# A change to a kernel

A Trainium2 kernel in raw Bass. Each change is traced through the code before it is run; then its result is given, and at the end why.

## The inputs

From the reference program:

~~~python
D_MODEL = 1024
BATCH = 1
SEQ = 1024
DEPTH = 2
GRID_W = 64
CTX_LEN = 256
MIX_WIDTH = 2 * D_MODEL
S5_WIDTH = MIX_WIDTH // 2
RG_WIDTH = MIX_WIDTH - S5_WIDTH
IN_WIDTH_EVEN = 2 * S5_WIDTH + 2 * RG_WIDTH
S5_GROUP = 16
S5_GROUPS = S5_WIDTH // S5_GROUP
S5_STATE = 64
S5_CHUNK = 128
RG_HEADS = 4
RG_HEAD_DIM = RG_WIDTH // RG_HEADS
RG_C = 8.0
CONV_W = 4
ML_WIDTH = MIX_WIDTH
IN_WIDTH_ODD = 2 * ML_WIDTH
ML_HEADS = 4
ML_HEAD_DIM = ML_WIDTH // ML_HEADS
ML_QKV_BLOCK = 4
ML_CHUNK = 64
EPS = 1e-6
kernel_name = 'hybrid_s5_rglru_mlstm_prefix_dit'
~~~

The reference program's inputs, by name, type and shape:

~~~text
x: float32 [1, 1024, 1024]
c: float32 [1, 1024]
ctx: float32 [1, 256, 1024]
c_ctx: float32 [1024]
norm_g: float32 [2, 1024]
mod_w: float32 [2, 1024, 3072]
mod_b: float32 [2, 3072]
final_g: float32 [1024]
e_w_in: float32 [1, 1024, 4096]
e_w_out: float32 [1, 2048, 1024]
s5_a_re: float32 [1, 2, 64, 64]
s5_a_im: float32 [1, 2, 64, 64]
s5_log_dt: float32 [1, 2, 64]
s5_b_re: float32 [1, 2, 64, 64, 16]
s5_b_im: float32 [1, 2, 64, 64, 16]
s5_c_re: float32 [1, 2, 64, 16, 64]
s5_c_im: float32 [1, 2, 64, 16, 64]
s5_d: float32 [1, 1024]
s5_glu_w: float32 [1, 1024, 1024]
s5_glu_b: float32 [1, 1024]
rg_conv_w: float32 [1, 4, 1024]
rg_conv_b: float32 [1, 1024]
rg_wa: float32 [1, 2, 4, 256, 256]
rg_ba: float32 [1, 2, 1024]
rg_wx: float32 [1, 2, 4, 256, 256]
rg_bx: float32 [1, 2, 1024]
rg_lam: float32 [1, 2, 1024]
o_w_in: float32 [1, 1024, 4096]
o_w_out: float32 [1, 2048, 1024]
ml_conv_w: float32 [1, 4, 2048]
ml_conv_b: float32 [1, 2048]
ml_wq: float32 [1, 512, 4, 4]
ml_wk: float32 [1, 512, 4, 4]
ml_wv: float32 [1, 512, 4, 4]
ml_w_if: float32 [1, 2, 3, 2048, 8]
ml_b_if: float32 [1, 2, 8]
ml_norm_g: float32 [1, 2048]
ml_skip: float32 [1, 2048]
~~~

## The kernel

This version passes the check below. Parts that the changes do not touch are left out, as marked.

~~~python
import math
from contextlib import ExitStack
import concourse.bass as bass
import concourse.mybir as mybir
F32 = mybir.dt.float32
F32R = mybir.dt.float32r
ALU = mybir.AluOpType
ACT = mybir.ActivationFunctionType
AX = mybir.AxisListType
P = 128
BANK = 512
D = 1024
DT = D // P
CTX, LAT = 256, 1024
TOK = CTX + LAT
# ... lines 16 to 23 left out
GB = 4
NB = G // GB
# ... lines 26 to 28 left out
RH, RD = 4, 256
MW = 2048
MT = MW // P
MH, MD = 4, 512
# ... lines 33 to 76 left out
def build(nc, A, out):
    with ExitStack() as ctx:
# ... lines 79 to 86 left out
        def sem(name):
            name = lineage(name)[0]
            if name not in sems:
                sems[name] = ctx.enter_context(nc.semaphore(name))
            return sems[name]
        def past(name, n):
            return sem(name), n + lineage(name)[1]
# ... lines 94 to 97 left out
        def mm(o, lhsT, rhs, k, n):
            return nc.tensor.matmul(o, lhsT, rhs, start=(k == 0), stop=(k == n - 1))
        AR0 = -(-nc.sbuf_base // 32) * 32
        AR = sb("arena", 47520)
        ps = ctx.enter_context(nc.psum_tensor("ps", [P, 8, BANK], F32))
# ... lines 103 to 119 left out
        ones = sb("ones", 128)
# ... lines 121 to 123 left out
        W = sb("weights", 2048)
        Wv = W[:, :].rearrange("p (s k n) -> p s k n", s=2, k=DT)
# ... lines 126 to 157 left out
        xm_d = dram("ml_xm", [MT, P, TOK])
# ... lines 159 to 191 left out
        ew_out = A["e_w_out"][0].rearrange("(h k p) (m n) -> h m p k n", p=P, n=P, h=2)
        def rb(o, n):
            return at(RB + o, n)
        bn = rb(0, 2048).rearrange("p (r q h) -> p r q h", r=2, h=HC)
        cn = rb(2048, 2048).rearrange("p (h r q) -> p h r q", r=2, h=HC)
        X = rb(0, 1024).rearrange("p (s g c) -> p s g c", s=2, g=GB)
        BBsum = rb(1024, 1024).rearrange("p (h g) -> p h g", h=HC)
        CTsum = rb(10240, 1024).rearrange("p (h g) -> p h g", h=HC)
        PWEsum = rb(13824, 512).rearrange("p (k g) -> p k g", g=G)
        PWFsum = rb(5504, 640).rearrange("p (k g) -> p k g", g=G)
        Gb = [rb(2048, 1280), rb(14336, 1280)]
        Gv = [g.rearrange("p (g r k h) -> p g r k h", g=GB, r=2, h=HC) for g in Gb]
        BT = rb(4096, 2048).rearrange("p (r h g) -> p r h g", r=2, h=HC)
        CT = rb(6144, 2048).rearrange("p (r h g) -> p r h g", r=2, h=HC)
        BB = rb(8192, 2048).rearrange("p (r h g) -> p r h g", r=2, h=HC)
        Q = rb(10240, 1280).rearrange("p (k r g) -> p k r g", r=2, g=G)
        PWE = rb(11520, 1024).rearrange("p (k r g) -> p k r g", r=2, g=G)
        PWF = rb(12544, 1280).rearrange("p (k r g) -> p k r g", r=2, g=G)
        AL = rb(13824, 256).rearrange("p (v g) -> p v g", v=4)
# ... lines 211 to 215 left out
        SH, HG = NJ // RH, G // 2
        SPs = [[scanP[:, 128 * h + 64 * v:128 * h + 64 * v + 64].rearrange("p (r g) -> p r g", r=2) for v in range(2)] for h in range(2)]
        nat = rb(14336, 1280).rearrange("p (v q) -> p v q", q=64)
        Eg = rb(15616, 1024).rearrange("p (r g c) -> p r g c", r=2, g=GB)
        Ub = [W[:, o:o + 640].rearrange("p (g j) -> p g j", g=GB) for o in (0, 1408)]
# ... lines 221 to 224 left out
        y_b = y_d.rearrange("k (g h) (t j) -> (k g) t h j", h=HC, t=T)
        u_stage = at(XTo, 2 * TOK).rearrange("p (z s j) -> p z s j", z=2, s=T)
# ... lines 227 to 234 stand in the diff
        xcb = rb(2572, 2 * TOK).rearrange("p (s t) -> p s t", s=2)
        RT = rb(5132, 2 * TOK).rearrange("p (s t) -> p s t", s=2)
        IT = rb(7692, 2 * TOK).rearrange("p (s t) -> p s t", s=2)
        AT = rb(10252, 2 * TOK).rearrange("p (s t) -> p s t", s=2)
        TT = rb(12812, CV)
        HH = rb(14095, 2 * TOK).rearrange("p (s t) -> p s t", s=2)
        SG = rb(0, 2 * TOK).rearrange("p (s t) -> p s t", s=2)
        lt = scanP[:, 0:96].rearrange("p (v c) -> p v c", v=6)
        BBs = W[:, 640:896]
# ... lines 244 to 246 left out
        pg1 = rb(3840, 640)
        nident = rb(11264, P)
        Xw = [[rb(4480, 512), W[:, 896:1408]], [rb(4992, 512), rb(3328, 512)]]
        AO = rb(0, DT * TOK).rearrange("p (k t) -> p k t", k=DT)
        YT = at(YTo, DT * TOK).rearrange("p (k t) -> p k t", k=DT)
        gst0 = GW[:, 0:TOK]
        gst = rb(8704, 2 * TOK).rearrange("p (s t) -> p s t", s=2)
# ... lines 254 to 262 left out
        vtmp = rb(11392, GB * HC)[0:HC].rearrange("p (g h) -> p g h", g=GB)
# ... lines 264 to 298 left out
        ow_in = A["o_w_in"][0].rearrange("(k p) (m n) -> m p k n", p=P, n=P)
        ow_out = A["o_w_out"][0].rearrange("(h k p) (m n) -> h m p k n", p=P, n=P, h=MH)
# ... lines 301 to 307 stand in the diff
            return max([x for x in range(m) if Z_BANKS[x] == Z_BANKS[m]], default=0)
        NQ, QW, QB = 4, 2 * P, 1 + LAT // (2 * P)
# ... lines 310 to 326 left out
        def slot_done(i, *x):
            return LO * i + (SLOT_AT[x] + 1)
        def alias(name, n, o, dtype=F32):
            return over(name, n, AR0 + 4 * o, dtype)[:, :]
        SM = alias("att_small", 1424, 27152)
        YB = SM[:, 0:400].rearrange("p (d j i h) -> p d j i h", d=2, j=QB, i=NBLK)
        TB = SM[:, 400:440].rearrange("p (d h j) -> p d h j", d=2, h=MH)
        TR = SM[0:64, 440:480].rearrange("p (d h j) -> p d h j", d=2, h=MH)
# ... lines 335 to 353 left out
        Ps = (PH, PL)
        Qs = [alias(f"q_part{q}", 2048, 38816 + 2048 * q, F32R).rearrange("p (z k t) -> p z k t", z=2, k=4) for q in range(2)]
# ... lines 356 to 361 stand in the diff
        Cs, Xs = (CH, CL), (XcH, XcL)
        BDv = [A12[:, P * q:P * q + P] for q in range(2)]
# ... lines 364 to 435 left out
        def _(sp):
# ... lines 437 to 445 left out
            for s in range(2):
                sp.dma_start(Wv[:, s], ew_in[s:s + 1].rearrange("m p k n -> p (m k) n")).then_inc(sem(f"u_w{s}"), 16)
            sp.wait_ge(*past("xt_ready", 24))
            sp.dma_start(xt_d, at(XTo, DT * TOK)).then_inc(sem("xt_spilled"), 16)
            for m in range(2, DT):
                sp.wait_ge(*past("u_wh", m - 1))
                sp.wait_ge(*(past("u_wd", 2) if m < 4 else past("u_wl", m - 3)))
                sp.dma_start(Wv[:, m % 2], ew_in[m:m + 1].rearrange("m p k n -> p (m k) n")).then_inc(sem(f"u_w{m % 2}"), 16)
# ... lines 454 to 459 left out
            with sp.Fori(0, NB // 2) as i:
# ... lines 461 to 463 left out
            def branch_out(i):
                sp.wait_ge(*past("rg_bo", 2 * i + 2))
                sp.dma_start(bo_d[2 * i:2 * i + 2].rearrange("s p t -> p s t"), HH).then_inc(sem("bo_stored"), 16)
            sp.wait_ge(*past("v_mm1", NB // 2))
            for i in range(RH):
                for s in range(2):
                    sp.wait_ge(*(past(f"rg_pmm{s}", 2 * i) if i else past(f"e_mm{s}", NB // 2)))
                    sp.dma_start(Wv[:, s], ew_in[2 * i + 16 + s:2 * i + 17 + s].rearrange("m p k n -> p (m k) n")).then_inc(sem(f"rg_w{s}"), 16)
                if not i:
                    sp.wait_ge(*past("v_stored", 16 * NB))
                for s in range(2):
                    sp.wait_ge(*past(f"rg_gmm{s}", 4 * i))
# ... lines 476 to 478 left out
                for s in range(2):
                    sp.wait_ge(*past(f"rg_pmm{s}", 2 * i + 1))
                    sp.dma_start(Wv[:, s], ew_in[2 * i + 24 + s:2 * i + 25 + s].rearrange("m p k n -> p (m k) n")).then_inc(sem(f"rg_w{s}"), 16)
                    if i and s == 0:
                        branch_out(i - 1)
            def gate_weight(i, z):
                sp.wait_ge(*past(f"gs_mm{z}", 3 * i))
                sp.dma_start(Wv[:, z], ew_in[bass.ds(2 * i + 8 + z, 1)].rearrange("m p k n -> p (m k) n")).then_inc(sem(f"gs_w{z}"), 16)
            def batch_rows(b, x, name):
                sp.dma_start(Fgs[x], g_d[bass.ds(b, 1)].rearrange("b p n -> p (b n)")).then_inc(sem(name), 16)
                sp.dma_start(Fu[x], u_b[bass.ds(GB * b, GB)].rearrange("g q j -> q g j")).then_inc(sem(name), 16)
                for g in range(GB):
                    sp.dma_start(Mb[x][:, g], m_d[bass.ds(GB * b + g, 1)]).then_inc(sem(name), 16)
            def map_rows(i, z):
                for s in range(2):
                    sp.wait_ge(*past(f"f_mm{s}", 2 * i + z))
                    batch_rows(4 * i + 2 * z + s, s, f"f_in{s}")
            for s in range(2):
# ... lines 497 to 509 stand in the diff
                sp.dma_start(Wv[:, s], glu_v[s]).then_inc(sem(f"glu_w{s}"), 16)
# ... lines 511 to 518 stand in the diff
                    sp.wait_ge(*past(f"y_stored{s}", 16 * GB * min(k0 + n, NB // 2 - s)))
# ... lines 520 to 526 stand in the diff
            sp.wait_ge(*past("mod1_cols", 1))
            for s in range(2):
                sp.dma_start(GS[s], gs_d[s]).then_inc(sem(f"glu_g{s}"), 16)
            with sp.Fori(1, DT // 2) as i:
                for s in range(2):
                    sp.wait_ge(*past("glu_wl", 2 * i + (s - 1)))
                    sp.dma_start(Wv[:, s], glu_v[bass.ds(2 * i + s, 1)].rearrange("m p k n -> p (m k) n")).then_inc(sem(f"glu_w{s}"), 16)
                    sp.wait_ge(*past("glu_ao", 2 * i + (s - 1)))
                    sp.dma_start(GS[s], gs_d[bass.ds(2 * i + s, 1)].rearrange("o p t -> p (o t)")).then_inc(sem(f"glu_g{s}"), 16)
            def mix_weights(h, i):
                for s in range(2):
                    sp.dma_start(Wv[:, s], ew_out[h, bass.ds(2 * i + s, 1)].rearrange("m p k n -> p (m k) n")).then_inc(sem(f"eo_w{s}"), 16)
            sp.wait_ge(*past("glu_wl", DT))
            mix_weights(0, 0)
            for s in range(2):
# ... lines 542 to 556 stand in the diff
            sp.wait_ge(*past("eo_wl", MT))
            for s in range(2):
                sp.dma_start(Wv[:, s], ow_in[s]).then_inc(sem(f"xz_w{s}"), 16)
# ... lines 560 to 577 left out
            with sp.Fori(1, MT // 2) as i:
                for s in range(2):
                    input_weight(i, s)
            for m in range(MT):
# ... lines 582 to 584 left out
                if m == 13:
                    sp.wait_ge(*past("rows_t", 1))
# ... lines 587 to 591 left out
            def value_rows(i, k):
                sp.dma_start(Xm[:, k % 2], xm_d[bass.ds(4 * i + k, 1)].rearrange("k p t -> p (k t)")).then_inc(sem(f"xm_in{k % 2}"), 16)
# ... lines 594 to 605 left out
            def head(i, last):
                for k in (2, 3):
                    sp.wait_ge(*past("lo_mm", slot_done(i, "v", 3 * k - 4)))
                    value_rows(i, k)
                if not (isinstance(i, int) and i == 0):
# ... lines 611 to 613 left out
                if not last:
                    for k in range(2):
                        sp.wait_ge(*past("lo_mm", slot_done(i, "v", 3 * k + 8)))
                        value_rows(i + 1, k)
                after_mixed(i, 0)
                sp.wait_ge(*past("lo_mm", LO * i + LO))
# ... lines 620 to 626 left out
            for z in range(2):
                sp.wait_ge(*past(f"cq_stored{z}", 16 * MT // 2))
            sp.wait_ge(*past("xz_mm0", MT))
# ... lines 630 to 640 stand in the diff
            head(0, False)
            with sp.Fori(1, MH - 1) as i:
                head(i, False)
# ... lines 644 to 681 left out
        def _(pe):
# ... lines 683 to 686 left out
            def modulation_rows(c, first=0, end=DT):
# ... lines 688 to 693 left out
                for k in range(first, end):
                    last = mm(ps[0:2, 4 + c % 2, 0:n], csv[:, k, :], modw[c][:, k], k, DT)
# ... lines 696 to 715 left out
            for b in range(NBLK):
                last = mm(ps[:, 6, b:b + 1], sq_sum0[:, P * b:P * b + P], ones[:, 0:1], 0, 1)
# ... lines 718 to 725 left out
            for b, (o, n) in ((0, (ps[:, 5, 0:CTX], 2)), (2, (ps[:, 6], 4)), (6, (ps[:, 7], 4))):
                last = mm(o, ones[:, :], diag0[:, b:b + n].rearrange("p b c -> p (b c)"), 0, 1)
# ... lines 728 to 734 left out
            def u_product(m, k):
                for q, (a, b) in enumerate(PARTS):
                    for t0, n in SEGS:
                        last = mm(ps3[m % 2][:, t0:t0 + n], wu[m][:, a, k], hs[b][:, k, t0:t0 + n], 3 * k + q, 3 * DT)
# ... lines 739 to 748 left out
            for m in range(2, DT):
# ... lines 750 to 764 left out
                elif 4 <= m < 6:
# ... lines 766 to 769 left out
            with pe.Fori(0, NB // 2) as i:
                for s in range(2):
# ... lines 772 to 774 left out
                    for r in range(2):
                        for g in range(GB):
# ... lines 777 to 780 left out
                            mm(ps[:, r, P * g:P * g + P], X[:, s, g], ident[:, :], 0, 2)
                            last = mm(ps[:, r, P * g:P * g + P], Xw[s][r][:, P * g:P * g + P], (nident, ident)[r][:, :], 1, 2)
                    last.then_inc(sem(f"x_t{s}"), 1)
                    for g in range(GB):
                        for d in range(2):
                            rw = slice(64 * d, 64 * d + 64)
                            for r in range(2):
                                last = mm(ps[0:HC, 6 + d, P * g:P * g + P], BBv[rw, s, r, :, g],
# ... lines 789 to 800 left out
            def branch_head(i):
# ... lines 802 to 815 left out
                for u in range(4):
                    d, s = u // 2, u % 2
                    for m in range(2):
# ... lines 819 to 822 left out
                        last.then_inc(sem(f"rg_gmm{m}"), 1)
# ... lines 824 to 834 left out
            def outputs(i, z, s):
# ... lines 836 to 842 left out
                for g in range(GB):
                    o = ps[:, 2 * s + g // 2, NJ * (g % 2):NJ * (g % 2) + NJ]
                    mm(o, Mb[x][:, g], Fu[x][:, g], 0, 3)
                    for r in range(2):
                        last = mm(o, Fgv[x][:, g, r, 1:1 + T, :].rearrange("p k h -> p (k h)"), Zb[:, s, r, g], 1 + r, 3)
# ... lines 848 to 860 left out
            def modulation_columns():
                quads = ident[:, :].rearrange("p (g c) -> p g c", g=MQ)[:, :, 0:2]
                for z, x, c, n in ((0, 0, 0, 4), (0, MN, 16, 4), (1, 0, 32, 4), (1, MN, 64, 3)):
                    for t in range(2):
                        o = ps[:, 7, c:c + 4 * n].rearrange("p (g t w) -> p g t w", t=2, w=2)[:, :, t]
                        pe.wait_ge(*past("mod1_row", 2))
                        last = mm(o, mod1_rows[z][:, x + P * t:x + P * t + P], quads[:, 0:n], 0, 1)
                last.then_inc(sem("mod1_cols"), 1)
            gate_rows(0, 0, (2,))
            pe.wait_ge(*past("rg_ev0", 6 * RH))
            pe.wait_ge(*past("rg_ev1", 6 * RH))
# ... lines 872 to 884 left out
            def three_parts(o, wp, xs, k, n):
                for q, (a, b) in enumerate(PARTS):
                    for t0, w in SEGS:
                        last = mm(o[:, t0:t0 + w], wp[:, a, k], xs[b][:, k, t0:t0 + w], 3 * k + q, 3 * n)
# ... lines 889 to 893 left out
            with pe.Fori(0, DT // 2) as i:
# ... lines 895 to 907 left out
            def fold_sums(t):
                pe.wait_ge(*past("bdt_ready", t + 1))
                pe.wait_ge(*past("fold_ev", t))
                mm(ps[:, 7, P:2 * P], BDT[:, 0], BDT[:, 1], 0, 1)
                for m in range(3):
                    c = 16 * (m // 2)
                    fold = mm(ps[:, 7, c:c + 16], BDT[:, m], WIF[m][:, bass.ds(t, 1)].rearrange("p o d n -> p (o d n)"), m % 2, 2 - m // 2)
                fold.then_inc(sem("fold_mm"), 1)
            def mix(h, i, s, leaving=False, fold=None):
                xs, low = ((AOs, "ao_low"), (BOs, "bo_low"))[h]
                pe.wait_ge(*past("eo_wl", 2 * i + (DT * h + s + 1)))
# ... lines 919 to 938 left out
            with pe.Fori(1, DT // 2 - 1) as i:
                mixed_pair(0, i)
            mixed_pair(0, DT // 2 - 1, True)
            with pe.Fori(0, DT // 2) as i:
                mixed_pair(1, i)
            fold_transposes(MT - 1)
            def square_sums(k):
                for b in range(NBLK):
                    last = nc.tensor.matmul(ps[:, 0, b:b + 1], squares[:, k, P * b:P * b + P], ones[:, 0:1],
# ... lines 948 to 955 left out
            for n_, (b, o, n) in enumerate(((2, ps[:, 4], 4), (6, ps[:, 5], 4), (0, ps[:, 6, 0:CTX], 2))):
                pe.wait_ge(*past("diag_ready", n_ + 1))
                mm(o, ones[:, :], diag[:, b:b + n].rearrange("p b c -> p (b c)"), 0, 1).then_inc(sem("scale_mm"), 1)
# ... lines 959 to 961 left out
            for s in range(2):
                pe.wait_ge(*past(f"xz_split{s}", 1))
            for k in range(DT):
                pe.wait_ge(*past("ht1_low", k + 1))
                for s in range(2):
                    for q, (a, b) in enumerate(PARTS):
                        for j, (t0, n) in enumerate(XSEGS[s]):
                            last = mm(psP[s][j], WXs[s][:, a, k], HTs[b][:, k, t0:t0 + n], 3 * k + q, 3 * DT)
# ... lines 970 to 978 left out
            def mixer_input(i, s):
                m = 2 * i + s
                pe.wait_ge(*past(f"xz_split{s}", i + 1))
                pe.wait_ge(*past("xm_ev", m - 1))
                for k in range(DT):
                    for q, (a, b) in enumerate(PARTS):
                        for o, (t0, n) in zip(psP[s], XSEGS[s]):
                            last = mm(o, WXs[s][:, a, k], HTs[b][:, k, t0:t0 + n], 3 * k + q, 3 * DT)
                last.then_inc(sem(f"xz_mm{s}"), 1)
            def output_gate(m):
                s = m % 2
                o = psf[:, z_bank(m) * BANK:(z_bank(m) + 2) * BANK]
# ... lines 991 to 999 stand in the diff
                for k in range(DT):
                    if m == MT - 1 and k == 6:
                        pe.wait_ge(*past("z_ev", 14))
# ... lines 1003 to 1005 left out
                    elif m == 1 and k == 6:
                        gate_rows_spread()
                    for q, (a, b) in enumerate(PARTS):
                        for t0 in (0, BANK):
                            last = mm(o[:, t0:t0 + BANK], WXs[s][:, a, k], HTs[b][:, k, CTX + t0:CTX + t0 + BANK], 3 * k + q, 3 * DT)
# ... lines 1011 to 1023 left out
            def gate_rows_spread():
                pe.wait_ge(*past("gsel_ready", 1))
                pe.wait_ge(*past("gquad_ready", 1))
                for g in range(GQ):
                    t0 = GN * g
                    for c0 in range(0, TOK, BANK):
                        x0, x1 = max(t0, c0), min(t0 + GN, c0 + BANK)
                        if x0 < x1:
                            last = mm(psG[:, x0:x1], gsel[:, g], gquad[:, x0 - t0:x1 - t0], 0, 1)
                last.then_inc(sem("gates_spread"), 1)
            def slot(i, *x):
                c = SLOT_AT[x]
                n, i_ = (c - NLO, i) if c >= NLO else (max(m for m in range(LO) if m % NLO == c), i - 1)
                if not (c < NLO and isinstance(i, int) and i == 0):
# ... lines 1038 to 1043 left out
            def value(i, n):
                k, c = n // 3, n % 3
                if c == 0:
# ... lines 1047 to 1054 stand in the diff
                for h in range(2):
                    o = slot(i, "q", q, h)
                    for k in (2 * h, 2 * h + 1):
                        pe.wait_ge(*past("xc_low", 4 * i + (k + 1)))
                        for n, (a, b) in enumerate(PARTS):
                            last = mm(o[:, QW * (k % 2):QW * (k % 2) + QW], Cs[a][:, k], Xs[b][:, k, CTX + QW * q:CTX + QW * q + QW], n, 3)
                    last.then_inc(sem("lo_mm"), 1)
            def score(i, q, p):
# ... lines 1063 to 1065 left out
                for j in range(2):
                    I = 2 * p + j
                    for k in range(4):
                        for n, (a, b) in enumerate(PARTS):
                            last = mm(o[:, QW * j:QW * j + QW], Xs[a][:, k, P * I:P * I + P], Qs[b][:, q % 2, k], 3 * k + n, 12)
                last.then_inc(sem("lo_mm"), 1)
            def value_sums(i, q, j):
                u0 = isinstance(i, int) and i == 0 and q == 0
# ... lines 1074 to 1077 left out
                if u0 and j == 0:
                    pe.wait_ge(*past("z_ev", MT))
                if not u0:
                    pe.wait_ge(*past("h_ev", 8 * i + (2 * q + j - 1)))
                for d in range(2):
                    Is = sources(q, j, d)
                    for n, I in enumerate(Is):
                        c = PIECE_AT[q][I, d] + P * j
                        for m, (a, b) in enumerate(PARTS):
                            mm(ps[:, 2 + 2 * j + d], Ps[a][:, q % 2, c:c + P], Vs_[b][:, I], 3 * n + m, 3 * len(Is))
            def weight_sums(i, q, j):
                u0 = isinstance(i, int) and i == 0 and q == 0
                if j == 1:
                    pe.wait_ge(*past("rd_ready", 8 * i + (2 * q + 1)))
                elif not u0:
                    pe.wait_ge(*past("mx_ev", 8 * i + 2 * q))
                for d in range(2):
                    c = QW * d + P * j
                    last = mm(ps[:, 6, 2 * j + d:2 * j + d + 1], Sp[:, q % 2, c:c + P], ones[:, 0:1], 0, 1)
# ... lines 1097 to 1108 left out
            def head(i, last_head):
                value(i, 0)
                for p in range(NPR):
                    value(i, p + 1)
                    score(i, 0, p)
                    if p in (2, 4) and not (isinstance(i, int) and i == 0):
# ... lines 1115 to 1140 left out
            with pe.Fori(1, MT // 2 - 1) as i:
                mixer_input(i, 1)
                gate_sums(i - 1, 1)
                mixer_input(i + 1, 0)
                gate_sums(i, 0)
            mixer_input(MT // 2 - 1, 1)
# ... lines 1147 to 1154 stand in the diff
                        nc.tensor.transpose(ps[:, 5, 64 * j:64 * j + 64], rA[0:64, P * j:P * j + P], ident[0:64, 0:64])
                    pe.wait_ge(*past("yr_ready", 1))
# ... lines 1157 to 1163 stand in the diff
                head(i, False)
            head(MH - 1, True)
# ... lines 1166 to 1198 left out
        def _(act):
# ... lines 1200 to 1236 left out
            def u_weights_high(m):
                act.wait_ge(*past(f"u_w{m % 2}", 16 * (m // 2) + 16))
                nc.scalar.activation(wu[m][:, 0], Wv[:, m % 2], ACT.Copy).then_inc(sem("u_wh"), 1)
# ... lines 1240 to 1310 left out
            with act.Fori(0, NB // 2 - 1) as i:
# ... lines 1312 to 1323 left out
            with act.Fori(0, RH) as i:
                act.wait_ge(*past("rg_bo", 2 * i))
# ... lines 1326 to 1336 left out
                for u in range(4):
# ... lines 1338 to 1340 left out
                    for m, (dst, c0) in enumerate(((RT, C_BA), (IT, C_BX))):
                        act.wait_ge(*past(f"rg_gmm{m}", 4 * i + (u + 1)))
# ... lines 1343 to 1353 left out
            def gate_rows(i, z, js):
                if 0 in js:
                    act.wait_ge(*past(f"gs_stored{z}", 16 * i))
                first = isinstance(i, int) and i == 0 and z == 0
# ... lines 1358 to 1366 left out
            def yb(i, z, s):
                return 2 if isinstance(i, int) and 4 * i + 2 * z + s == NB - 1 else s
            def outputs_taken(i, z, s):
                act.wait_ge(*past(f"f_mm{s}", 2 * i + (z + 1)))
                x = yb(i, z, s)
                if x < 2:
                    act.wait_ge(*past(f"y_stored{s}", 2 * 16 * GB * i + 16 * GB * z))
                nc.scalar.activation(Yb[x].rearrange("p (a b) j -> p a (b j)", a=2),
                                     ps[:, 2 * s:2 * s + 2, 0:2 * NJ], ACT.Gelu_apprx_tanh).then_inc(sem(f"y_ev{s}"), 1)
# ... lines 1376 to 1379 left out
            def outputs(i, z, s):
                outputs_taken(i, z, s)
# ... lines 1382 to 1387 left out
            act.wait_ge(*past("rg_bo", 2 * RH))
# ... lines 1389 to 1399 left out
            def glu_weight_high(i, s):
                act.wait_ge(*past(f"glu_w{s}", 16 * i + 16))
                high(WPs[s][:, 0], Wv[:, s], "glu_wh")
            def outputs_high(k):
                act.wait_ge(*past(f"y_in{k // 2 if k < DT - 1 else 4}", 16))
                high(YTs[0][:, k], YF32[:, k], "y_high")
# ... lines 1406 to 1408 left out
                outputs(NB // 4 - 1, 0, s)
            act.wait_ge(*past("gs_stored0", 16))
# ... lines 1411 to 1423 stand in the diff
            for k in range(3, DT):
                outputs_high(k)
            act.wait_ge(*past("bo_stored", 16 * RH))
# ... lines 1427 to 1440 left out
            def mix_weight_high(i, s):
                act.wait_ge(*past(f"eo_w{s}", 16 * i + 16))
                high(WPs[s][:, 0], Wv[:, s], "eo_wh")
            def glu_gates(i, s):
# ... lines 1445 to 1448 left out
                act.wait_ge(*past("glu_ao", t))
# ... lines 1450 to 1459 left out
            def mixed_high(k):
                act.wait_ge(*past("glu_ao", k + 1))
# ... lines 1462 to 1485 left out
            with act.Fori(1, DT // 2 - 1) as i:
# ... lines 1487 to 1500 left out
            with act.Fori(0, DT // 2 - 1) as i:
# ... lines 1502 to 1511 left out
            def mixer_rows(m, s):
# ... lines 1513 to 1515 left out
                act.dma_start(xm_d[bass.ds(m, 1), :, 0:CTX].rearrange("o p t -> p (o t)"), xmp[:, s, 1:1 + CTX]).then_inc(sem(f"xm_stored{s}"), 16)
                act.dma_start(xm_d[bass.ds(m, 1), :, CTX:TOK].rearrange("o p t -> p (o t)"), xmp[:, s, LOFF + 1:LOFF + 1 + LAT]).then_inc(sem(f"xm_stored{s}"), 16)
# ... lines 1518 to 1527 left out
            with act.Fori(1, MT // 2) as i:
# ... lines 1529 to 1544 left out
                nc.scalar.activation(zo[:, s], psf[:, z_bank(m) * BANK:(z_bank(m) + 2) * BANK], ACT.Sigmoid).then_inc(sem("zs_ready"), 1)
# ... lines 1546 to 1557 left out
            def queries_high(i, q):
                for h in range(2):
                    act.wait_ge(*past("lo_mm", slot_done(i, "q", q, h)))
                    high(Qs[0][:, q % 2, 2 * h:2 * h + 2].rearrange("p k t -> p (k t)"), slot_bank("q", q, h), "vq_high", MD ** -0.5)
            for m in range(MT):
# ... lines 1563 to 1567 left out
                if m == 0:
# ... lines 1569 to 1574 left out
                    for n, r in enumerate((rLI, rLF)):
                        nc.scalar.activation(r[0:32], psG[64 * n:64 * n + 32], ACT.Identity, bias=BI[64 * n:64 * n + 32, :])
                        for o, x in zip(natural(r, slice(32, 64)), (psG[64 * n + 32:64 * n + 64, 0:CTX], psG[64 * n + 32:64 * n + 64, CTX:TOK])):
                            last = nc.scalar.activation(o, x, ACT.Identity, bias=BI[64 * n + 32:64 * n + 64, :])
# ... lines 1579 to 1590 stand in the diff
                elif m == 12:
                    columns_high_in(0)
                elif m == MT - 2:
                    maps_high(0)
            store_gate(MT - 1)
            def value_high(i, n):
# ... lines 1597 to 1599 left out
                act.wait_ge(*past("lo_mm", slot_done(i, "v", n)))
                high(Vs_[0][:, bs, P * k:P * k + P], slot_bank("v", n)[:, 0:w].rearrange("p (b c) -> p b c", c=P), "vq_high")
            def decays(i, q):
# ... lines 1603 to 1605 left out
                if not (isinstance(i, int) and i == 0 and q < 2):
# ... lines 1607 to 1614 left out
            def weights_high(i, q, p):
                act.wait_ge(*past("p_ready", 20 * i + (5 * q + p + 1)))
                if p == 0 and not (isinstance(i, int) and i == 0 and q < 2):
# ... lines 1618 to 1620 left out
            def head_out(i, q, j):
                act.wait_ge(*past("rd_ready", 8 * i + (2 * q + j + 1)))
                if not (isinstance(i, int) and i == 0 and q == 0):
# ... lines 1624 to 1628 left out
            def first_queries(i):
                if not (isinstance(i, int) and i == 0):
# ... lines 1631 to 1681 left out
            with act.Fori(1, MH - 1) as i:
# ... lines 1683 to 1697 left out
        def _(dve):
# ... lines 1699 to 1741 left out
            def norm(l):
                dve.wait_ge(*past(f"rms{l}", 1))
                if l == 0:
# ... lines 1745 to 1748 left out
                    for m in range(2):
                        dve.wait_ge(*past("u_wh", m + 1))
                        V.tensor_tensor(wu[m][:, 1], Wv[:, m], wu[m][:, 0].bitcast(F32), ALU.subtract).then_inc(sem("u_wd"), 1)
# ... lines 1752 to 1926 left out
            with dve.Fori(0, RH) as i:
# ... lines 1928 to 1944 left out
                dve.wait_ge(*past("rg_bo", 2 * i))
# ... lines 1946 to 1974 left out
                def recurrence(u):
                    d, s = u // 2, u % 2
                    dve.wait_ge(*past("rg_sq", 4 * i + (u + 1)))
                    if u == 0:
                        dve.wait_ge(*past("bo_stored", 16 * i))
# ... lines 1980 to 1982 left out
                    else:
# ... lines 1984 to 1989 left out
                        V.tensor_tensor(HH[:, s], HH[:, s], SG[:, s], ALU.mult).then_inc(sem("rg_bo"), 1)
# ... lines 1991 to 1995 left out
            dve.wait_ge(*past("rg_bo", 2 * RH))
# ... lines 1997 to 2012 left out
            def glu_mixed(i, s):
# ... lines 2014 to 2020 left out
                V.tensor_tensor(ao.rearrange("p k (j t) -> p (k j) t", t=T), SZ.rearrange("p (t j) -> p j t", t=T),
                                GS[s].rearrange("p (j t) -> p j t", t=T), ALU.mult).then_inc(sem("glu_ao"), 1)
# ... lines 2023 to 2028 left out
            with dve.Fori(0, DT // 2 - 1) as i:
# ... lines 2030 to 2072 left out
            with dve.Fori(1, DT // 2 - 1) as i:
# ... lines 2074 to 2083 left out
            with dve.Fori(0, DT // 2 - 1) as i:
# ... lines 2085 to 2100 left out
            with dve.Fori(0, MT // 2) as i:
# ... lines 2102 to 2123 left out
            def output_gate(m):
                s = m % 2
                dve.wait_ge(*past("zs_ready", m + 1))
                V.tensor_tensor(zo[:, s], psf[:, z_bank(m) * BANK:(z_bank(m) + 2) * BANK], zo[:, s], ALU.mult).then_inc(sem("z_ev"), 1)
            def skipped(m):
                s = m % 2
                dve.wait_ge(*past("z_ev", m + 1))
# ... lines 2131 to 2138 left out
            def gate_tile(m):
                output_gate(m)
                skipped(m)
# ... lines 2142 to 2151 left out
            gate_tile(1)
            dve.wait_ge(*past("lf_exp", 1))
            log1p(link, rA, rB, rC, rM, rests={1: lambda: gate_tile(2), 3: lambda: gate_tile(3), 8: lambda: gate_tile(4), 13: lambda: gate_tile(5)})
            link(V.tensor_scalar(rLF, rLF, 0.0, None, ALU.min))
            link(V.tensor_tensor(rLF, rLF, rM, ALU.subtract))
            V.memset(TR[:, 0, 0, 0:1], 0.0).then_inc(sem("em_free"), 1)
            link(V.tensor_tensor_scan(rC, rRes, rLF, 0.0, ALU.mult, ALU.add))
            gate_tile(6)
# ... lines 2160 to 2166 left out
            last.then_inc(sem("yr_ready"), 1)
            idl = ident[0:64, 0:64].rearrange("p (d h) -> p d h", d=2)[:, :, 0:MH].unsqueeze(3).to_broadcast([64, 2, MH, QB])
# ... lines 2169 to 2186 stand in the diff
                    nat_ = {step_of(d, b): b for b in range(QB)}
                    J0, J1 = nat_[q], nat_[q + 1]
# ... lines 2189 to 2223 left out
                    out_weights_low(k)
            def query_low(i, q, h):
                dve.wait_ge(*past("vq_high", 20 * i + EVICTED["q", q, h]))
                o, hi = (Qs[x][:, q % 2, 2 * h:2 * h + 2].rearrange("p k t -> p (k t)") for x in (1, 0))
                V.scalar_tensor_tensor(out=o, in0=slot_bank("q", q, h), scalar=MD ** -0.5, in1=hi.bitcast(F32), op0=ALU.mult, op1=ALU.subtract).then_inc(sem("vq_ev"), 1)
            for m in range(10, MT):
                if m == MT - 1:
                    for h in range(2):
                        query_low(0, 0, h)
                gate_tile(m)
                if m == 12:
                    columns_low(0)
                elif m == MT - 2:
                    maps_low(0)
            def first_queries(i, then=()):
                for q in range(2):
                    for h in range(2):
                        if q or not (isinstance(i, int) and i == 0):
# ... lines 2242 to 2259 left out
            def head(i, last_head):
                k_ = [0]
                first = isinstance(i, int) and i == 0
# ... lines 2263 to 2277 left out
                def weigh(q, p):
# ... lines 2279 to 2287 left out
                    dve.wait_ge(*past("lo_mm", slot_done(i, "s", q, p)))
# ... lines 2289 to 2397 left out
        def _(pool):
            GP = nc.gpsimd
            GP.memset(ident[:, :], 0.0).then_inc(sem("consts"), 1)
            GP.memset(ones[:, :], 1.0).then_inc(sem("consts"), 1)
# ... lines 2402 to 2405 left out
            for m in range(2, DT):
                pool.wait_ge(*past("u_wh", m + 1))
                GP.tensor_tensor(wu[m][:, 1], Wv[:, m % 2], wu[m][:, 0].bitcast(F32), ALU.subtract).then_inc(sem("u_wl"), 1)
# ... lines 2409 to 2454 left out
            pool.wait_ge(*past("rg_bo", 2 * RH))
# ... lines 2456 to 2458 left out
            pool.wait_ge(*past("bo_stored", 16 * RH))
# ... lines 2460 to 2463 left out
            pool.wait_ge(*past("glu_ao", DT - 1))
# ... lines 2465 to 2498 left out
            def input_weight(i, s):
# ... lines 2500 to 2502 left out
                GP.tensor_tensor(WXs[s][:, 0], Wv[:, s], ones[:, :].unsqueeze(1).to_broadcast([P, DT, P]), ALU.mult).then_inc(sem("w_high"), 1)
# ... lines 2504 to 2508 left out
                GP.tensor_tensor(WXs[s][:, 1], Wv[:, s], WXs[s][:, 0].bitcast(F32), ALU.subtract).then_inc(sem(f"xz_split{s}"), 1)
# ... lines 2510 to 2544 left out
            def value_weight(i, k):
                pool.wait_ge(*past("bm2", 3))
                if k >= 2:
                    pool.wait_ge(*past("lo_mm", slot_done(i, "v", 3 * k - 4)))
                elif not (isinstance(i, int) and i == 0):
                    pool.wait_ge(*past("lo_mm", slot_done(i - 1, "v", 3 * k + 8)))
                GP.tensor_tensor(BDv[k % 2].rearrange("p (b o) -> p b o", o=4), bmask2, W4[:, 2, bass.ds(4 * i + k, 1)].to_broadcast([P, 32, 4]), ALU.mult).then_inc(sem("bdv_ready"), 1)
# ... lines 2552 to 2608 left out
def kernel(**inputs):
# ... lines 2610 to 2615 left out
    for name, a in inputs.items():
        a = np.ascontiguousarray(a)
        arrays[f"in_{name}"] = a
        A[name] = nc.dram_tensor(f"in_{name}", a.shape, _mybir.dt.from_np(a.dtype), kind="ExternalInput").ap()
# ... lines 2620 to 2622 left out
~~~

## The check

Each version is built for the chip and then run in the instruction-level simulator with its race detector on. The run must end, and the outputs must be finite and agree with the reference within bounds. A version can fail by a data race, a semaphore race, a deadlock, NaN or inf, wrong values, a read of memory that it has not written, or a refusal by the build. The simulator fills memory that was never written with NaN and refuses most reads of bytes that still belong to an earlier tile. The race detector takes semaphore waits and drains, with what follows from them, as order. Queue order serves between TensorE's matmuls and transposes, except in the row-tile case below; on another engine it does not order a compute instruction's write after an earlier compute instruction's read, whatever the distance. It also counts as data races, when nothing orders them, two engines on one PSUM bank and 32-partition quadrant, reads included; two matmuls from different row tiles of one tiling mode into one bank and quadrant; and two Pool instructions in which different Q7 cores both read or both write the same 16 partitions, the cores being counted from each operand's start partition. A wait on an engine's compute instruction covers its earlier compute instructions. Most reads of SBUF or PSUM bytes last written under another tensor's name are refused, padding included.

## Change 1, to the kernel above

~~~diff
--- before.py
+++ after.py
@@ -227,8 +227,8 @@
         Fg = rb(0, 2560).rearrange("p (s n) -> p s n", s=2)
         Fgs = [Fg[:, 0], Fg[:, 1], rb(8704, 1280)]
         Fgv = [f.rearrange("p (g r k h) -> p g r k h", g=GB, r=2, h=HC) for f in Fgs]
-        Mb = [rb(o, 512).rearrange("p (g c) -> p g c", g=GB) for o in (2560, 3072, 16128)]
-        Fu = [rb(o, 640).rearrange("p (g j) -> p g j", g=GB) for o in (3584, 4224, 13312)]
+        Mb = [rb(o, 512).rearrange("p (g c) -> p g c", g=GB) for o in (2560, 3712, 16128)]
+        Fu = [rb(o, 640).rearrange("p (g j) -> p g j", g=GB) for o in (3072, 4224, 13312)]
         Zb = rb(4864, 2560).rearrange("p (s r g j) -> p s r g j", s=2, r=2, g=GB)
         Yb = [rb(o, 640).rearrange("p (g j) -> p g j", g=GB) for o in (7424, 8064, 1280)]
         xrp = rb(0, 2 * PAD).rearrange("p (s t) -> p s t", s=2)
@@ -301,7 +301,7 @@
         row = [at(28576 + 1280 * n, TOK)[0:64] for n in range(8)]
         rLI, rLF, rA, rB, rC, rM, rRes, rO = row
         gs1 = MODv[:, 1, 16:24]
-        Z_BANKS = (0, 3, 0, 3, 0, 6, 3, 0, 6, 3, 0, 3, 5, 0, 3, 5)
+        Z_BANKS = (0, 2, 0, 2, 4, 6, 0, 2, 4, 6, 0, 2, 0, 6, 2, 4)
         def z_bank(m):
             return Z_BANKS[m]
         def z_last(m):
@@ -356,6 +356,7 @@
         Xb = alias("xb_rows", 2 * LAT, 42912).rearrange("p (d t) -> p d t", d=2)
         Xm = alias("xm_tiles", 2 * TOK, 44960).rearrange("p (s t) -> p s t", s=2)
         Zt, Bt = [W[:, 1024 * q:1024 * q + 1024].rearrange("p (k t) -> p k t", k=4) for q in range(2)]
+        Xm0 = W[:, 0:TOK]
         Hb = GW[:, 0:1024].rearrange("p (j e) -> p j e", j=2)
         CR, CH, CL = [over(n, 512, GW0 + 4 * o, t)[:, :].rearrange("p (k c) -> p k c", k=4)
                       for n, o, t in (("qk_map_full", 1536, F32), ("qk_map_part0", 1024, F32R), ("qk_map_part1", 1536, F32R))]
@@ -497,13 +498,20 @@
                 sp.wait_ge(*past(f"rg_pmm{s}", 2 * RH))
             for z in range(2):
                 gate_weight(0, z)
-            branch_out(RH - 1)
             sp.wait_ge(*past("g_stored0", 16 * NB // 2))
             sp.wait_ge(*past("g_stored1", 16 * NB // 2))
-            map_rows(0, 0)
-            with sp.Fori(0, NB // 4 - 1) as i:
+            for s in range(2):
+                sp.wait_ge(*past(f"rg_gmm{s}", 4 * RH))
+            sp.wait_ge(*past("rg_bo", 2 * RH - 1))
+            batch_rows(0, 0, "f_in0")
+            gate_weight(1, 0)
+            sp.wait_ge(*past("rg_bo", 2 * RH))
+            batch_rows(1, 1, "f_in1")
+            branch_out(RH - 1)
+            for i in range(NB // 4 - 1):
                 for z in range(2):
-                    gate_weight(i + 1, z)
+                    if i or z:
+                        gate_weight(i + 1, z)
                     map_rows(i + z, 1 - z)
             def glu_weight(s):
                 sp.wait_ge(*past(f"gs_mm{s}", 12))
@@ -511,8 +519,6 @@
             glu_weight(0)
             sp.wait_ge(*past("gs_stored0", 64))
             batch_rows(NB - 2, 2, "f_in2")
-            sp.wait_ge(*past("f_mm0", NB // 2 - 1))
-            batch_rows(NB - 1, 0, "f_in3")
             sp.wait_ge(*past("gs_mm1", 12))
             for q, (k0, n) in enumerate(((0, 2), (2, 2), (4, 2), (6, 1), (7, 1))):
                 for s in range(2):
@@ -520,7 +526,10 @@
                 if k0 == DT - 1:
                     sp.wait_ge(*past("y_stored2", 16 * GB))
                 sp.dma_start(YF32[:, k0:k0 + n], y_d[k0:k0 + n].rearrange("k p t -> p k t")).then_inc(sem(f"y_in{q}"), 16)
-                if q == 0:
+                if q == 1:
+                    sp.wait_ge(*past("f_mm0", NB // 2 - 1))
+                    batch_rows(NB - 1, 0, "f_in3")
+                elif q == 2:
                     glu_weight(1)
             for s in range(2):
                 sp.wait_ge(*past(f"gs_stored{s}", 64))
@@ -542,15 +551,22 @@
                 sp.wait_ge(*past(f"glu_mm{s}", 4))
             for q in range(2):
                 sp.dma_start(XT[:, 4 * q:4 * q + 4], xt_d.rearrange("p (k t) -> p k t", k=DT)[:, 4 * q:4 * q + 4]).then_inc(sem(f"xt_in{q}"), 16)
-            sp.wait_ge(*past("glu_ao", DT))
-            sp.wait_ge(*past("bo_stored", 16 * RH))
-            for q in range(4):
+            def branch_rows(q):
                 sp.dma_start(BF32[:, 2 * q:2 * q + 2], bo_d[2 * q:2 * q + 2].rearrange("k p t -> p k t")).then_inc(sem(f"bo_in{q}"), 16)
-            for h in range(2):
-                with sp.Fori(1 - h, DT // 2) as i:
-                    for s in range(2):
-                        sp.wait_ge(*past("eo_wl", 2 * i + (DT * h + s - 1)))
-                        sp.dma_start(Wv[:, s], ew_out[h, bass.ds(2 * i + s, 1)].rearrange("m p k n -> p (m k) n")).then_inc(sem(f"eo_w{s}"), 16)
+            def next_mix_weights(h, i, s):
+                sp.wait_ge(*past("eo_wl", 2 * i + (DT * h + s - 1)))
+                sp.dma_start(Wv[:, s], ew_out[h, bass.ds(2 * i + s, 1)].rearrange("m p k n -> p (m k) n")).then_inc(sem(f"eo_w{s}"), 16)
+            for i in range(1, DT // 2):
+                for s in range(2):
+                    next_mix_weights(0, i, s)
+                    if i == 1 and s == 0:
+                        sp.wait_ge(*past("glu_ao", DT))
+                        sp.wait_ge(*past("bo_stored", 16 * RH))
+                    if i < 3:
+                        branch_rows(2 * i + s - 2)
+            with sp.Fori(0, DT // 2) as i:
+                for s in range(2):
+                    next_mix_weights(1, i, s)
             def input_weight(i, s):
                 sp.wait_ge(*past(f"xz_split{s}", i))
                 sp.dma_start(Wv[:, s], ow_in[bass.ds(2 * i + s, 1)].rearrange("m p k n -> p (m k) n")).then_inc(sem(f"xz_w{s}"), 16)
@@ -630,11 +646,13 @@
             map_rows_in(0)
             for s in range(2):
                 sp.wait_ge(*past(f"xm_stored{s}", 32 * MT // 2))
+                sp.wait_ge(*past(f"xz_split{s}", MT))
+            sp.dma_start(Xm0, xm_d[0]).then_inc(sem("xm_in0"), 16)
+            for s in range(2):
                 sp.wait_ge(*past(f"xz_mm{s}", MT))
-            for k in range(2):
-                value_rows(0, k)
-            for s in range(2):
-                sp.wait_ge(*past(f"xz_split{s}", MT))
+            value_rows(0, 1)
+            sp.wait_ge(*past("lo_mm", slot_done(0, "v", 2)))
+            for s in range(2):
                 for nm in ("z", "b"):
                     sp.wait_ge(*past(f"{nm}_stored{s}", 16 * MT // 2))
             mixing_rows(0, 0)
@@ -991,9 +1009,9 @@
                 pe.wait_ge(*past(f"xz_split{s}", MT // 2 + m // 2 + 1))
                 if m < 2:
                     pe.wait_ge(*past("xm_ev", MT - 1 + m))
-                elif m == 5:
+                elif m == 4:
                     pe.wait_ge(*past("rows_ready", 2))
-                elif m == 12:
+                elif m == 13:
                     pe.wait_ge(*past("em_free", 2))
                 if m >= 2:
                     pe.wait_ge(*past("z_ev", z_last(m) + 1))
@@ -1047,8 +1065,9 @@
                     pe.wait_ge(*past("bdv_ready", 4 * i + (k + 1)))
                     pe.wait_ge(*past(f"xm_in{k % 2}", 32 * i + (16 * (k // 2) + 16)))
                 o = slot(i, "v", n)
+                x = Xm0 if isinstance(i, int) and i == 0 and k == 0 else Xm[:, k % 2]
                 for b in range(4 * c, min(4 * c + 4, NBLK)):
-                    last = mm(o[:, P * (b % 4):P * (b % 4) + P], Xm[:, k % 2, P * b:P * b + P], BDv[k % 2], 0, 1)
+                    last = mm(o[:, P * (b % 4):P * (b % 4) + P], x[:, P * b:P * b + P], BDv[k % 2], 0, 1)
                 last.then_inc(sem("lo_mm"), 1)
             def queries(i, q):
                 pe.wait_ge(*past("c_low", i + 1))
@@ -1147,8 +1166,8 @@
             gate_sums(MT // 2 - 2, 1)
             for m in range(MT):
                 output_gate(m)
-                if m == 9:
-                    pe.wait_ge(*past("z_ev", 9))
+                if m == 11:
+                    pe.wait_ge(*past("z_ev", 10))
                     pe.wait_ge(*past("rows_ready", 2))
                     pe.wait_ge(*past("em_ready", 1))
                     for j in range(LBLK):
@@ -1157,7 +1176,7 @@
                     for b in range(NBLK):
                         nc.tensor.transpose(psf[:, 6 * BANK + 64 * b:6 * BANK + 64 * b + 64], rB[0:64, P * b:P * b + P], ident[0:64, 0:64])
                     pe.wait_ge(*past("tr_ready", 1))
-                    mm(ps[:, 2, 0:40], ones[0:64, :], TR.rearrange("p d h j -> p (d h j)"), 0, 1).then_inc(sem("rows_t"), 1)
+                    mm(ps[:, 7, P:P + 40], ones[0:64, :], TR.rearrange("p d h j -> p (d h j)"), 0, 1).then_inc(sem("rows_t"), 1)
             queries(0, 1)
             head(0, False)
             with pe.Fori(1, MH - 1) as i:
@@ -1411,13 +1430,13 @@
             glu_weight_high(0, 0)
             for s in range(2):
                 act.wait_ge(*past(f"z_ready{s}", NB // 2))
-            outputs_taken(NB // 4 - 1, 1, 0)
             for k in range(2):
                 outputs_high(k)
+            outputs_taken(NB // 4 - 1, 1, 0)
+            outputs_high(2)
             outputs_taken(NB // 4 - 1, 1, 1)
             for s in range(2):
                 outputs_stored(NB // 4 - 1, 1, s)
-            outputs_high(2)
             for z in range(3):
                 act.wait_ge(*past(f"mod1_mm{z}", (11, 11, 10)[z]))
             glu_weight_high(0, 1)
@@ -1579,12 +1598,12 @@
                         last.then_inc(sem("rows_ready"), 1)
                     act.wait_ge(*past("lf_abs", 1))
                     nc.scalar.activation(rA, rA, ACT.Exp, scale=-1.0).then_inc(sem("lf_exp"), 1)
-                elif m == 7:
+                elif m == 9:
                     act.wait_ge(*past("m_ready", 1))
                     act.wait_ge(*past("em_free", 1))
                     nc.scalar.activation(rA[0:32, 0:LAT], rM[0:32, CTX:TOK], ACT.Exp, scale=-1.0)
                     nc.scalar.activation(rA[32:64, 0:LAT][:, ::-1], rM[32:64, CTX:TOK], ACT.Exp, scale=-1.0).then_inc(sem("em_ready"), 1)
-                elif m == 8:
+                elif m == 10:
                     act.wait_ge(*past("xr_ready", 1))
                     for d in range(2):
                         act.dma_start(xr_d[MH * d:MH * d + MH, :], rO[32 * d:32 * d + MH, 0:LAT]).then_inc(sem("xr_stored"), 16)
@@ -2169,18 +2188,18 @@
             tbl = rC.rearrange("p (b c) -> p b c", c=QW)[:, :, QW - 1].unsqueeze(1).unsqueeze(1).to_broadcast([64, 2, MH, QB])
             dve.wait_ge(*past("em_free", 1))
             V.tensor_tensor(TR, idl, tbl, ALU.mult).then_inc(sem("tr_ready"), 1)
-            gate_tile(7)
-            gate_tile(8)
+            for m in range(7, 11):
+                gate_tile(m)
             dve.wait_ge(*past("rows_t", 1))
             yt = psf[:, 6 * BANK:6 * BANK + 640].rearrange("p (b c) -> p b c", c=64)
             for d in range(2):
                 flat = YB[:, d].rearrange("p j i h -> p (j i) h")
                 for j in range(2):
                     V.tensor_copy(flat[:, j::NBLK + 2], yt[:, j::2, 32 * d:32 * d + MH])
-            V.tensor_copy(TB, ps[:, 2, 0:40].rearrange("p (d h j) -> p d h j", d=2, h=MH))
+            V.tensor_copy(TB, ps[:, 7, P:P + 40].rearrange("p (d h j) -> p d h j", d=2, h=MH))
             V.tensor_copy(EMT, ps[:, 5].rearrange("p (j d c) -> p j d c", j=LBLK, d=2)[:, :, :, 0:MH]).then_inc(sem("em_free"), 1)
             dve.wait_ge(*past("em_free", 2))
-            gate_tile(9)
+            gate_tile(11)
             for q in range(QB - 1):
                 for d in range(2):
                     t = TB[:, d, :, q]
~~~

### Trace

1. Hunks in order.
- Mb/Fu: the offsets of Mb[1] and Fu[0] in the RB area change.
- Z_BANKS: start banks of the 16 output-gate tiles.
- Xm0: new view W[:, 0:1280].
- SP, mapping rows: batches 0 and 1 load ahead of branch_out(3), and the Fori becomes a Python loop.
- SP, batch NB-1 and glu_weight(1): moved between y_in loads.
- SP, mix weights: branch_rows interleaved with ew_out loads; the h=1 loop stays a Fori.
- SP, value rows: xm_d[0] goes to Xm0, with new waits.
- PE output_gate: the rows_ready wait moves from m=5 to m=4, the em_free wait from 12 to 13.
- PE value: picks Xm0 for head 0, k=0.
- PE transposes: m=9 to m=11, z_ev 9 to 10; the table sum moves from bank 2 to bank 7, columns 128 to 167.
- ACT: outputs_taken and outputs_high(2) are reordered; the row steps move from m=7, 8 to m=9, 10.
- DVE: gate tiles 7 to 10 run before rows_t, TB is read from bank 7, and gate_tile(11) follows.

2. Mb/Fu. Mb[0] is 2560..3071, Fu[0] 3072..3711, Mb[1] 3712..4223, Fu[1] 4224..4863; Zb starts at 4864. Nothing overlaps.

3. Could batch 0 land on live recurrence data? It writes 0..1279 and 2560..3711. SG[0] is 0..1279 and xcb[0] is 2572..3851. With `d, s = u // 2, u % 2`, s=0 finishes at u=2, and `rg_bo` 2*RH-1 = 7 follows its multiply; both `rg_gmm` reach 16, so PE has read xcb. Batch 1 touches 1280..2559 and 3712..4863 (SG[1], the end of xcb[0] and xcb[1]) and waits rg_bo 8. The remaining DVE reads of xcb stand in unprinted lines. Nothing printed breaks this.

4. SP loop. i=0, z=0 skips gate_weight(1, 0), already issued; map_rows(0, 1) follows. Then z=1: gate_weight(1, 1), map_rows(1, 0). From map_rows(0, 1) on the sequence equals the old one. Batch NB-1 now comes after y_in1, whose waits are y_stored of k groups up to 4. ACT does outputs_high(0), (1) before outputs_taken(NB // 4 - 1, 1, 0); these need y_in0 only, which precedes f_in3 on SP. outputs_high(2) needs y_in1, also before it. No cycle shows there.

5. Mix weights. i=1, s=0 waits eo_wl 1, then glu_ao DT; then branch_rows(0), (1), (2), (3) for (1,0), (1,1), (2,0), (2,1). Every q is issued once, and i=3 issues none. h=1 starts at eo_wl 8-1 = 7, as before. The eo_w counts are unchanged.

6. Xm0. W's last readers are the ow_in splits, and `xz_split{s}` MT is awaited before the DMA. PE waits xm_in0 16 for k=0 and reads x = Xm0 under the name W. Zt (0..1023) and Bt (1024..2047) overwrite it only after lo_mm reaches slot_done(0, "v", 2), the last of the three k=0 products. Xm[:, 0] first fills with k=2 behind the same slot wait and the xz_mm waits. This closes.

7. PSUM pairs. Starts 0, 2, 4, 6 with two banks each are disjoint, so z_last by equal start is exact. m=1 takes banks 2, 3 behind xm_ev 16, all mixer tiles evacuated. m=4 takes 4, 5 behind rows_ready 2; psG's exact banks are not printed, but m=5 in 6, 7 also comes after that wait.

8. Transposes at m=11 go to bank 5 and to psf 3072..3711, i.e. bank 6 and columns 0..127 of bank 7. z_ev 10 means tiles 8 (banks 4, 5) and 9 (6, 7) are evacuated. The sum goes to bank 7, 128..167. Its start flag clears bits over the bank but not data, per the Trainium skill's PSUM page, so finished transposes keep their values. m=12 uses bank 0; m=13 (bank 6) waits em_free 2 and m=15 (bank 4) is behind it. DVE reads 5, 6, 7 before em_free 2. Closed.

9. Deadlock around rows_t? DVE runs tiles 7 to 10 first. Tile 10 needs zs_ready 11, hence PE m=10 in bank 0, z_last 6, z_ev 7. ACT's exp step at m=9 waits m_ready and em_free 1, which come before DVE tile 7 as far as printed. PE at m=11 needs z_ev 8 and then 10. DVE reaches rows_t with z_ev 11. No cycle.

10. Is each gate tile consumed exactly once? Before: tiles up to 6, then 7, 8, 9, then `for m in range(10, MT): ... gate_tile(m)`, giving 16 increments of z_ev, matching PE's `past("z_ev", MT)`. After: 7, 8, 9, 10, then 11, and then the later loop. That loop is outside every hunk and still reads `range(10, MT)`. So gate_tile(10) and gate_tile(11) run again, and z_ev ends at 18.

11. Follow the second gate_tile(10). It waits zs_ready 11, already met, then reads psf at bank 0, 1 and reads and writes zo[:, 0]. The first gate_tile(10) raised z_ev to 11. PE m=12 is in bank 0 with z_last(12) = 10, so of z_ev it waits only for 11 and then starts writing banks 0, 1. After the first gate_tile(11) and the em_free work, DVE reads those banks with nothing making it precede or follow PE's tile 12. It waits on no zs_ready 13, and PE waits on nothing that covers the repeated read. This is an unordered PE write against a DVE read on one bank and quadrant.

12. ACT's sigmoid of tile 12 also writes zo[:, 0], against the repeated multiply. The second gate_tile(11) has the same form: bank 2 with PE m=14 (z_last 11, z_ev 12). The extra increments also release later waits two tiles early: z_ev 14 is reached after true tile 11, since 12 + 2 = 14, while PE expects tile 13 evacuated. Extra increments of this kind loosen waits and do not block any.

13. Ranking: the repeated tiles 10 and 11 are certain on every schedule. They would give wrong gate rows too, but the race detector should meet the PSUM access to banks 0, 1 (or zo) first. The left-out waits in skipped() could order only the part after output_gate. The forecast is a data race.

Verdict before the run: it fails with a data race (chance of passing: 4 in 100).

### Result

The version failed with a data race.

~~~text
PsumBankConflict: PSUM bank conflict (core 0): DVE READ(ps) and the earlier PE WRITE(ps) both use PSUM bank 0, partitions 0-31, and nothing orders them: the earlier instruction is PE instruction #6293 and engine DVE is only synchronized with PE instructions through #6264.
Prior Instruction I-5223 :  PE Matmult out=[dt.float32@ps_set:[[4096, 128], [1, 512]]] in=[dt.float32r@h_part0_65_set+5376:[[10240, 128], [1, 512]], dt.float32r@in_weight_parts0_73_set+1536:[[2048, 128], [1, 128]]] start_tensor_calc=False stop_tensor_calc=False tile_size=(128, 128) tile_position=(0, 0) 
Current Instruction I-14183 : DVE TensorTensor wait:S[zs_ready]>=11 out=[dt.float32@arena_set+23052:[[47520, 128], [1, 1024]]] in=[dt.float32@ps_set:[[4096, 128], [1, 1024]], dt.float32@arena_set+23052:[[47520, 128], [1, 1024]]] op=AluOpType.mult  update:S[z_ev]++1
~~~

## Trying a fix

Steps 10 and 11 found it: DVE instruction I-14183, with `zs_ready` >= 11 and 1024 elements of bank 0, is the second `gate_tile(10)`. PE I-5223 (#6293) writes that bank for what is likely tile 12. The later loop must start at 12.

~~~diff
--- before.py
+++ after.py
@@ -2246,5 +2246,5 @@
                 o, hi = (Qs[x][:, q % 2, 2 * h:2 * h + 2].rearrange("p k t -> p (k t)") for x in (1, 0))
                 V.scalar_tensor_tensor(out=o, in0=slot_bank("q", q, h), scalar=MD ** -0.5, in1=hi.bitcast(F32), op0=ALU.mult, op1=ALU.subtract).then_inc(sem("vq_ev"), 1)
-            for m in range(10, MT):
+            for m in range(12, MT):
                 if m == MT - 1:
                     for h in range(2):
~~~

Each tile is then consumed once: 7 to 10, 11, then 12 to 15, so `z_ev` ends at 16 and every PE wait on it means the tile it names. The branches at 12, `MT - 2` and `MT - 1` stay in the loop. The risk is a second fault hidden behind this one, in left-out waits around the moved row steps, the early batch loads or the new bank pairs; the printed counts close, so passing is likely. Chance of passing: 82 in 100.

The patched version passed the check.

The pass confirms that the repeated tiles were the fault. The patched version was not run on a chip. The patch cures it, adds no wait and gives up no part of the change; the other hunks passed only together. One phrase in the cause is wrong: "1024 elements of bank 0" are the 512 fp32 columns of bank 0 and the 512 of bank 1. Its "likely" is too weak: DVE's `rows_t` wait covers PE's tiles through 11, and tile 12 is the only later gate tile that starts at bank 0.

## Why change 1 failed

Two engines may not use one PSUM bank and 32-partition quadrant unless something orders them; the check states it, and so does the Trainium skill's PSUM page. Before the change DVE read each tile once, and the bank's next writer waited for that read. A chip could be harmed: that page reports `PSUM_COLLISION` and wrong read data, and the semaphore would also run two tiles ahead.

The trace in hindsight. The forecast was right, for the right cause. Step 10 decided it by counting calls, and step 11 found the pair of accesses. Step 13 is wrong about `skipped()`: its calls for the first tiles 10 and 11 run before the repeated read, as do left-out lines before the loop, so waits there could have ordered that read. The message's "only synchronized with PE instructions through #6264" shows that they did not. Recounted, z_last(10) = 6, z_last(11) = 7 and z_last(12) = 10 hold, and z_ev 14 does arrive after true tile 11. Steps 3 and 7 leaned on left-out lines, the other DVE reads of `xcb` and the banks of `psG`; the patched version keeps those hunks, and the check found nothing there. The `zo` overlap and early `z_ev` of step 12 come from the same repeated calls, which the patched version no longer makes. Its pass also settles the deadlock doubts of steps 4 and 9 for the simulator.

To carry over. When calls are moved out of a later loop to an earlier place, count how often each index runs over the whole engine program and compare the semaphore's final count with what its waiters expect, including loops outside the diff.
